# A change to a kernel

A Trainium2 kernel in raw Bass. Each change is traced through the code before it is run; then its result is given, and at the end why.

## The inputs

From the reference program:

~~~python
D_MODEL = 1024
BATCH = 1
SEQ = 256
DEPTH = 1
GRID_W = 64
MEM_LEN = 256
HG_HEADS = 8
HG_DIM = 128
HG_WIDTH = HG_HEADS * HG_DIM
HG_CHUNK = 64
NA_HEADS = 8
NA_DIM = 64
NA_WIDTH = NA_HEADS * NA_DIM
NA_KH = 8
NA_KW = 16
CA_HEADS = 4
CA_DIM = 128
CA_WIDTH = CA_HEADS * CA_DIM
N_BRANCH = 3
D_FF = 2816
CONV_W = 3
EPS = 1e-6
F_FLOOR = 1e-12
MASK_NEG = -1e30
IN_SIZES = (HG_WIDTH,) * 5 + (NA_WIDTH,) * 3 + (CA_WIDTH,) + (D_MODEL,) * N_BRANCH
IN_COLS = sum(IN_SIZES)
DEPTH_2 = 2
N_MIXERS = 2
N_RWKV_LAYERS = (DEPTH_2 + 1) // 2
N_GMLP_LAYERS = DEPTH_2 // 2
N_MEM = 256
RWKV_HEAD = 64
RWKV_HEADS = D_MODEL // RWKV_HEAD
LORA_DECAY = 64
LORA_AAA = 64
LORA_GATE = 160
GN_EPS = 64e-5
GMLP_CHUNK = 128
GMLP_WIDTH = 2 * D_MODEL
GMLP_GROUP_DIM = 128
GMLP_GROUPS = GMLP_WIDTH // GMLP_GROUP_DIM
XATTN_HEADS = 4
XATTN_HEAD_DIM = D_MODEL // XATTN_HEADS
RMS_EPS = 1e-6
_drawn_inputs = setup_inputs
def setup_inputs(seed=0):
    out = dict(first_inputs(seed))
    for name, value in second_inputs(seed + 1).items():
        if name != "x":
            out[name + "_2"] = value
    return out
def setup_inputs(seed=0):
    import zlib
    import numpy as np
    out = dict(_drawn_inputs(seed))
    spreads = {}
    factors = {'norm_mix': 3.487,
     'hg_gnorm': 4.847,
     'na_rpb': 3.557,
     'mem_norm': 8.0,
     'conv_b': 5.129,
     'mem_norm_2': 6.436,
     'xattn_norm_2': 8.0,
     'rwkv_w1_2': 4.467,
     'rwkv_w2_2': 4.595,
     'rwkv_k_k_2': 3.447,
     'rwkv_ln_b_2': 8.0,
     'gmlp_v_norm_2': 6.969,
     'ffn2_norm_2': 3.661,
     'gmlp_b_s_2': 2.883}
    for name, (base, spread) in spreads.items():
        noise = np.random.default_rng([zlib.crc32(name.encode()), seed]).standard_normal(out[name].shape)
        drawn = base * np.exp(spread * noise) if base else spread * noise
        out[name] = __import__('jax').numpy.asarray(drawn.astype(out[name].dtype))
    for name, factor in factors.items():
        out[name] = (out[name] * factor).astype(out[name].dtype)
    return out
~~~

## The kernel

This version passes the check below. Parts that the changes do not touch are left out, as marked.

~~~python
from contextlib import ExitStack
import numpy as np
import concourse.bass as bass
from concourse import mybir
F32 = mybir.dt.float32
F32R = mybir.dt.float32r
I32 = mybir.dt.int32
ALU = mybir.AluOpType
ACT = mybir.ActivationFunctionType
AX = mybir.AxisListType.X
P = 128
D = 1024
KT = D // P
T = 256
# ... lines 15 to 29 left out
LEVELS = (32, 16, 8, 4, 2, 1)
# ... lines 31 to 36 left out
COL_EPS, COL_GN_EPS = 40, 41
PARAMS = [
    ("norm_mix", 8), ("norm_ffn", 8), ("norm_final", 8), ("mem_norm", 8), ("hg_lb_logits", 16),
    ("hg_gnorm", 1), ("conv_w", 132), ("conv_b", 44), ("mem_norm_2", 8), ("ffn1_norm_2", 16),
# ... lines 41 to 44 left out
PCOL = {}
_at = 0
for _name, _n in PARAMS:
# ... lines 48 to 53 stand in the diff
C_RESET = 128 * len(CONSTS)
C_WINDOW = C_RESET + T
N_CONST = C_WINDOW + NA_COLS
SEGMENTS = [
    ("mem_k", 2, 2), ("mem_v", 2, 2), ("w_in", 40, 40), ("na_o", 4, 2), ("ca_o", 4, 2), ("hg_o", 4, 4),
    ("w_out", 4, 4), ("ffn0", 22, 33), ("ffn1", 22, 33), ("rw_r", 4, 4), ("rw_k", 4, 4), ("rw_v", 4, 4),
    ("lora", 0, 3), ("rw_o", 4, 4), ("mem2_k", 4, 4), ("mem2_v", 4, 4), ("xq0", 4, 4), ("xo0", 4, 4),
    ("ffn2", 22, 33), ("ffn3", 22, 33), ("gm_u", 8, 8), ("gm_v", 8, 8), ("gm_o", 4, 8),
    ("xq1", 4, 4), ("xo1", 4, 4), ("ffn4", 22, 33),
# ... lines 63 to 69 left out
N_BLK = _blk
OPERAND = {n: i for i, n in enumerate(
    ["mem", "mix0", "hg", "merged", "ffn0", "ffn1", "rw0", "rw1", "rw2", "rw3", "rw4", "rw5", "lora", "rw_o", "mem2",
# ... lines 73 to 79 stand in the diff
consts_in x_in mem_in mem2_in bias_in rows_in out_done piece_done high_done low_done op_high op_low u_evac
att_low zero_row inner_zero hidden_made hidden_high att_high att_gates norm_sq norm_part acc_done norm_sum
norm_var norm_std norm_out x_up gate_ready gate_scaled hidden_ready conv_mid gelu_ready dve_chain pool_chain
att_scores att_max att_exp att_prob att_turned att_turned_sb att_out lb_zero lb_exp bias_ready conv_done
hg_sig hg_silu hg_floor hg_log rw_kk rw_zero lora_mm gm_vvar hg_expo hg_exp hg_gh hg_keys hg_sc hg_kept hg_av
# ... lines 85 to 91 stand in the diff
class Link:
    def __init__(self, eng, sem):
        self.eng, self.sem, self.n, self.iv = eng, sem, 0, 0
# ... lines 95 to 103 left out
def build(nc, a):
    ctx = ExitStack()
    with ctx:
        def sb(name, shape):
            return ctx.enter_context(nc.sbuf_tensor(name, shape, F32))
        t = Bag()
        def both(name, pages=1):
            at = -(-nc.sbuf_base // 32) * 32
            plain = sb(name, [P, pages * FP])
# ... lines 113 to 115 left out
        t.x = sb("x", [P, FP])
# ... lines 117 to 119 left out
        t.raw = [sb(f"raw{i}", [P, 2048]) for i in range(RAW_SLOTS)]
        t.wh = [ctx.enter_context(nc.sbuf_tensor(f"wh{i}", [P, 1024], F32R)) for i in range(PIECE_SLOTS)]
        t.wl = [ctx.enter_context(nc.sbuf_tensor(f"wl{i}", [P, 1024], F32R)) for i in range(PIECE_SLOTS)]
# ... lines 123 to 129 stand in the diff
        t.pc = sb("pc", [P, KT * NCH])
        t.zrow = ctx.enter_context(nc.sbuf_tensor("zrow", [P, P], mybir.dt.bfloat16))
        t.ps = ctx.enter_context(nc.psum_tensor("ps", [P, 8, 512], F32))
# ... lines 133 to 136 left out
        def _(sp):
            load_program(sp, a, t, s)
# ... lines 139 to 152 left out
def par(t, name, i=0, n=1):
    c = PCOL[name] + i
    return t.param[:, c:c + n]
def tiles(ap, n=KT):
    return ap.rearrange("p (n t) -> p n t", n=n)
def load_program(sp, a, t, s):
    def load(n, slot, first=False):
        if not first:
            sp.wait_ge(s["low_done"], n * 2 - 2)
# ... lines 162 to 168 stand in the diff
    sp.dma_start(t.x[:], a.x_t).then_inc(s["x_in"], 16)
    for row in range(T // NA_COLS):
        part = slice(NA_COLS * (1 - row % 2), NA_COLS * (2 - row % 2))
        dst = t.page[14 + row // 2][part, :].rearrange("p (h r c) -> p h r c", h=NA_H, r=4)
        for h in range(NA_H):
            sp.dma_start(dst[:, h], a.bias_window(h, row)).then_inc(s["bias_in"], 16)
    rounds = N_BLK // RAW_SLOTS
    with sp.Fori(1, rounds) as i:
# ... lines 177 to 180 left out
def tensor_program(pe, t, s):
    ps = t.ps
    def split_mm(out, w, act, start, stop, weights_move=False):
        for q, (x, y) in enumerate(((0, 0), (0, 1), (1, 0))):
            left, right = (act[y], w[x]) if weights_move else (w[x], act[y])
            mm = pe.matmul(out, left, right, start=start and q == 0, stop=stop and q == 2, skip_group_check=True)
# ... lines 187 to 194 left out
    def up_block(n, bank, b, act, name=None):
# ... lines 196 to 207 left out
    def token_block(n, bank, b, act, name=None):
# ... lines 209 to 229 left out
    def project(seg, act, first=0, n=4, groups=1, token=False, name=None):
# ... lines 231 to 244 left out
    def norm_sum(name):
        for hf in range(2):
# ... lines 247 to 252 stand in the diff
        def down(step, blk, buf):
            pe.wait_ge(s["hidden_ready"], step + (f * FIT + 1))
            hid = hidden_parts(t, buf)
            for k in range(2):
                w = piece(blk, k)
                for j in range(KT):
                    mm = split_mm(ps[:, 4 + j // 2, (j % 2) * T:(j % 2 + 1) * T], [x[:, j * P:(j + 1) * P] for x in w],
                                  [x[:, k * T:(k + 1) * T] for x in hid], start=False, stop=False)
# ... lines 261 to 266 stand in the diff
            pe.wait_ge(s["zero_row"], 1)
        for bank in range(4, 8):
            pe.matmul(ps[:, bank, :], t.zrow[:, :], t.zrow[:, 0:1].broadcast_to([P, 512]), start=True, stop=True,
                      skip_group_check=True)
# ... lines 271 to 288 left out
    def attention(g0, heads, q, k, v, kcs, dcs, dst_rows, bias=None):
        def scores(g):
# ... lines 291 to 293 left out
            for qb in range(TB):
                if bias:
                    pe.matmul(ps[:, 4 + g % 2, qb * 256:(qb + 1) * 256], cst(t, "flip"), bias(h, qb),
                              start=True, stop=False, skip_group_check=True)
                for c in range(kcs):
                    mm = pe.matmul(ps[:, 4 + g % 2, qb * 256:(qb + 1) * 256], q(h, c)[:, qb * P:(qb + 1) * P],
                                   k(h, c), start=c == 0 and not bias, stop=c == kcs - 1, skip_group_check=bool(bias))
# ... lines 301 to 326 left out
    pe.wait_ge(s["consts_in"], 32)
    norm_sum("mem")
    mem_parts = (t.page_r[2], t.page_r[1])
    project("mem_k", mem_parts, n=2, name="mem")
    norm_sum("mix0")
    project("mem_v", mem_parts, n=2, token=True)
    project("w_in", norm_parts, name="mix0")
# ... lines 334 to 353 left out
    for i, (level, hh) in enumerate(HG_STEPS):
# ... lines 355 to 361 left out
        pe.wait_ge(s["hg_gh"], i + 1)
# ... lines 363 to 376 left out
    pe.wait_ge(s["hg_kept"], len(HG_STEPS))
    for h in range(HG_H):
        for qb in range(TB):
            for b in range(TB):
                kept = (t.page[14] if b == qb else t.page[15])[:, (h * 2 + b) * P:(h * 2 + b + 1) * P]
                mm = pe.matmul(ps[:, 4 + h // 2, (h % 2) * T + qb * P:(h % 2) * T + (qb + 1) * P],
                               t.page[1][:, b * D + h * HG_D:b * D + (h + 1) * HG_D], kept, start=b == 0, stop=b == 1)
# ... lines 384 to 387 left out
        pe.matmul(ps[:, q, :], cst(t, "ones"), t.page[6][:, q * 512:(q + 1) * 512],
                  start=True, stop=True).then_inc(s["hg_var"], 1)
# ... lines 390 to 396 stand in the diff
        project(seg, mix_parts(t, i), name=f"rw{i}")
    b = BLK["lora"]
# ... lines 399 to 403 left out
    for bank, i, w in ((4, 3, [[x[:, 0:P] for x in y] for y in first]),
                       (5, 4, [[x[:, 0:P] for x in y] for y in first]),
                       (6, 5, [[x[:, P:] for x in y] for y in first]),
                       (7, 5, [[x[:, k * P:(k + 1) * P] for k in range(KT)] for x in gate2])):
# ... lines 408 to 507 left out
        page = base[c // 4]
# ... lines 509 to 513 left out
    for n_ in range(NCH):
# ... lines 515 to 531 left out
        for c in range(KT):
            for e in range(2):
                cols = slice(c * P + e * RW_D, c * P + (e + 1) * RW_D)
                mm = pe.matmul(ps[po, 2 + c // 4, (c % 4) * P + e * CH:(c % 4) * P + (e + 1) * CH],
                               mat(RW_TT(t), c, e, b)[:, po], rhs[:, cols], start=True, stop=True,
                               skip_group_check=True)
# ... lines 538 to 596 left out
    memory_attention(0, "x0")
    ffn(2, "ffn2", "ffn2")
    ffn(3, "ffn3", "ffn3")
    norm_sum("mix2")
    operand("mix2")
    project("gm_u", norm_parts, groups=2)
    project("gm_v", norm_parts, groups=2, token=True)
    pe.wait_ge(s["gm_mask"], 1)
    for q in range(8):
        if q < 2:
            pe.wait_ge(s["gm_vout"], 1)
        else:
            pe.wait_ge(s["gm_mixed"], q - 1)
# ... lines 610 to 614 left out
        mm.then_inc(s["gm_mix"], 1)
# ... lines 616 to 630 left out
    memory_attention(1, "x1")
    ffn(4, "ffn4", "ffn4")
    norm_sum("fin2")
# ... lines 634 to 640 left out
def last_down(f):
    return BLK[f"ffn{f}"] + 3 * FIT - 1
# ... lines 643 to 648 left out
HG_STEPS = [(level, hh) for level in (64, *LEVELS, 128, "same") for hh in range(2)]
# ... lines 650 to 658 left out
def inv_buf(t, c):
    buf = t.sq[:, :] if c % 2 == 0 else t.work[:, :]
# ... lines 661 to 666 stand in the diff
    return t.page[8], t.page[9]
def RW_RBT(t):
# ... lines 669 to 675 left out
def norm_table(t, s):
    x, h, seg = t.x[:, :], t.h[:, :], SEG
    up = lambda n, f: (s["x_up"], 4 * f + 2, 2)
    rows = {
# ... lines 680 to 687 stand in the diff
        "ffn2": (x, (s["u_evac"], seg["xo0"] + 2, 2), ("ffn2_norm_2", 0), h),
        "ffn3": (x, (s["x_up"], 8 + 2, 2), ("ffn1_norm_2", 8), h),
        "mix2": (x, (s["x_up"], 12 + 2, 2), ("mix_norm_2", 8), h),
        "x1": (x, (s["u_evac"], seg["gm_o"] + 2, 2), ("xattn_norm_2", 8), h),
        "ffn4": (x, (s["u_evac"], seg["xo1"] + 2, 2), ("ffn2_norm_2", 8), h),
        "fin2": (x, (s["x_up"], 16 + 2, 2), ("final_norm_2", 0), h),
    }
    return rows
def NORM_HIGH(t, name):
    return {"mem": t.page_r[2], "mem2": t.page_r[4]}.get(name, t.sq_r)
def NORM_LOW(t, name):
    return {"mem": t.page_r[1], "mem2": t.page_r[3]}.get(name, t.h_r)
def scalar_program(act, a, t, s):
    ps = t.ps
# ... lines 702 to 714 left out
    def highs(seg, first=0, n=4):
# ... lines 716 to 722 left out
    def norm_squares(name, dst, halves=(0, 1)):
        i = NORM[name]
# ... lines 725 to 727 left out
        for hf in halves:
            act.wait_ge(sem, first + step * hf)
            c = slice(hf * 1024, (hf + 1) * 1024)
            f(dst[:, c], src[:, c], ACT.Square).then_inc(s["norm_sq"], 1)
    def log_root(dst, src, scale, col, var_read):
        f(dst, src, ACT.Ln, scale=scale, bias=t.stat[:, col:col + 1]).then_inc(s[var_read], 1)
    def norm_root(name):
        act.wait_ge(s["norm_sum"], NORM[name] + 1)
        log_root(t.rstd[:], ps[:, 4, 0:T], 1.0 / D, COL_EPS, "norm_var")
        act.wait_ge(s["norm_var"], NORM[name] + 1)
        f(t.rstd[:], t.rstd[:], ACT.Exp, scale=-0.5).then_inc(s["norm_std"], 1)
# ... lines 739 to 744 stand in the diff
            high(prev)
# ... lines 746 to 751 stand in the diff
                c = slice(k * T, (k + 1) * T)
                ins = f(t.sq_r[:, c], src[:, c], ACT.Copy, scale=par(t, gain[0], gain[1] + k))
# ... lines 754 to 759 left out
    def take(n, bank, b, dst, func=ACT.Copy):
# ... lines 761 to 765 left out
    def take_run(seg, page, first=0, n=4, func=ACT.Copy):
# ... lines 767 to 770 left out
    def take_groups(seg, page0, first, groups, func=ACT.Copy):
# ... lines 772 to 778 left out
    def take_tokens(seg, region, width, first=0, n=4, func=ACT.Copy):
# ... lines 780 to 783 left out
    def attention(g0, heads, scale, cols, dst, chores=()):
        def exp(g):
# ... lines 786 to 789 left out
            for qb in range(TB):
                src = ps[:, 4 + g % 2, qb * 256:(qb + 1) * 256]
                ins = f(buf[:, qb * 256:(qb + 1) * 256], src, ACT.Exp, bias=t.stat[:, st + 2 + qb:st + 3 + qb],
                        scale=scale, accum_out=t.stat[:, st + 4 + qb:st + 5 + qb])
# ... lines 794 to 808 left out
    norm_squares("mem", t.sq)
# ... lines 810 to 812 left out
    norm_root("mem")
    norm_squares("mix0", t.sq)
    act.wait_ge(s["lb_zero"], 1)
    f(t.lb[:, 16:32], t.lb[:, 0:16], ACT.Exp).then_inc(s["lb_exp"], 1)
    take_run("mem_k", t.page[10], n=2)
    norm_root("mix0")
    take_tokens("mem_v", t.page[10][:, 1024:2048], 512, n=2)
    take_run("w_in", t.page[0])
    take_tokens("w_in", t.page[1], D, first=4)
# ... lines 822 to 825 left out
    for src, dst in ((2, 11), (3, 12)):
        f(t.page[dst], t.page[src], ACT.Sigmoid).then_inc(s["hg_sig"], 1)
        f(t.page[src], t.page[src], ACT.Sigmoid, scale=-1.0).then_inc(s["hg_sig"], 1)
# ... lines 829 to 831 left out
    def forget_log(i):
        act.wait_ge(s["hg_floor"], i + 1)
        f(t.page[11 + i], t.page[11 + i], ACT.Ln).then_inc(s["hg_log"], 1)
# ... lines 835 to 841 left out
    for i, (level, hh) in enumerate(HG_STEPS):
        if level != "same":
            act.wait_ge(s["hg_expo"], i + 1)
            buf = t.page[13] if i % 2 == 0 else t.page[6]
            f(buf, buf, ACT.Exp).then_inc(s["hg_exp"], 1)
# ... lines 847 to 854 left out
    for q in range(4):
        c = slice(q * 512, (q + 1) * 512)
        act.wait_ge(s["hg_av"], q + 1)
        f(t.page[5][:, c], ps[:, 4 + q, :], ACT.Copy, scale=HG_D ** -0.5).then_inc(s["hg_o"], 1)
        act.wait_ge(s["hg_o"], q + 1)
        f(t.page[6][:, c], t.page[5][:, c], ACT.Square).then_inc(s["hg_sq"], 1)
    for q in range(4):
        act.wait_ge(s["hg_var"], q + 1)
        log_root(t.page[2][:, q * 512:(q + 1) * 512], ps[:, q, :], 1.0 / HG_D, COL_EPS, "hg_varsb")
    for q in range(4):
        act.wait_ge(s["hg_varsb"], q + 1)
        c = slice(q * 512, (q + 1) * 512)
        f(t.page[2][:, c], t.page[2][:, c], ACT.Exp, scale=-0.5).then_inc(s["hg_std"], 1)
# ... lines 868 to 871 left out
    def hidden_high(fi, st, k):
        act.wait_ge(s["hidden_made"], st + (fi * FIT + 1))
        f(hidden_parts(t, k)[0], t.work[:, k * 512:(k + 1) * 512], ACT.Copy).then_inc(s["hidden_high"], 1)
    def ffn(fi, seg, early, late, prev=None, end=lambda *step: None):
# ... lines 876 to 882 stand in the diff
        end(0, 0, 0, True)
        def two_steps(i, first=False):
# ... lines 885 to 895 left out
        if fi == 0:
            two_steps(0, first=True)
        last = trips - 1 if fi == N_FFN - 1 else trips
        with act.Fori(int(fi == 0), last) as i:
# ... lines 900 to 902 left out
    cw, cb = PCOL["conv_w"] + 44, PCOL["conv_b"]
    def conv_middle(st, tile, k, half):
        act.wait_ge(s["u_evac"], st * 2 + (SEG["ffn0"] + half + 1))
        for j in (2 * half, 2 * half + 1):
            col = tile + (j % 2 + FF // P * (j // 2))
            if isinstance(col, int):
                w, bias = t.param[:, cw + col:cw + col + 1], t.param[:, cb + col:cb + col + 1]
            else:
                w, bias = t.param[:, bass.ds(col + cw, 1)], t.param[:, bass.ds(col + cb, 1)]
            ins = f(t.page[k][:, j * T:(j + 1) * T], t.page[13][:, k * 1024 + j * T:k * 1024 + (j + 1) * T],
                    ACT.Identity, scale=w, bias=bias)
# ... lines 914 to 918 left out
    def conv_up(st, tile, k, first):
        conv_middle(st, tile, k, 1)
        act.wait_ge(s["conv_done"], st + 1)
# ... lines 922 to 935 stand in the diff
            operand_high(f"rw{step}", t.page[1 + step], t.page_r[10 + step],
                         lambda q: act.wait_ge(s["rw_mix"], 4 * step + q + 1))
# ... lines 938 to 948 left out
        ins = f(t.work[:, (2 + j) * T:(3 + j) * T], ps[:, 6 + j, 0:T], ACT.Sigmoid)
# ... lines 950 to 952 left out
    for which, name in ((0, "rwkv_w0_2"), (1, "rwkv_a0_2")):
# ... lines 954 to 957 left out
        for j in range(KT):
            ins = f(t.page[11 + which][:, j * T:(j + 1) * T], ps[:, 4 + j // 2, (j % 2) * T:(j % 2 + 1) * T],
                    ACT.Sigmoid, bias=par(t, name, j))
# ... lines 961 to 968 left out
    f(t.page[3], t.page[3], ACT.Exp, scale=-RATE).then_inc(s["rw_exp"], 1)
    f(t.page[4], t.page[2], ACT.Exp, scale=RATE).then_inc(s["rw_exp"], 1)
    f(t.page[10], t.page[2], ACT.Exp, scale=-RATE).then_inc(s["rw_exp"], 1)
    for q in range(4):
        act.wait_ge(s["rw_kkfloor"], q + 1)
        f(t.h[:, q * 512:(q + 1) * 512], t.h[:, q * 512:(q + 1) * 512], ACT.Ln).then_inc(s["rw_kkln"], 1)
    for q in range(4):
        act.wait_ge(s["rw_kkln"], q + 1)
        f(t.h[:, q * 512:(q + 1) * 512], t.h[:, q * 512:(q + 1) * 512], ACT.Exp,
          scale=-0.5).then_inc(s["rw_kkvar"], 1)
# ... lines 979 to 982 left out
    for q in range(12):
# ... lines 984 to 986 left out
        f(dst[:, b * D + half * 512:b * D + (half + 1) * 512], ps[:, 4 + q % 4, :], ACT.Copy).then_inc(s["rw_t_sb"], 1)
# ... lines 988 to 992 left out
    for n_ in range(NCH):
        po = slice(CH * (n_ % 2), CH * (n_ % 2 + 1))
        act.wait_ge(s["rw_rhs"], n_ + 1)
        f(t.page[5][po, 512:1024], ps[po, 1, :], ACT.Copy, scale=-1.0).then_inc(s["rw_rhs_sb"], 1)
# ... lines 997 to 1013 left out
    for q in range(4):
        c = slice(q * 512, (q + 1) * 512)
        act.wait_ge(s["rw_varsb"], q + 1)
        f(t.page[2][:, c], t.page[2][:, c], ACT.Exp, scale=-0.5).then_inc(s["rw_std"], 1)
    operand_high("rw_o", t.page[7], t.page_r[10], lambda q: act.wait_ge(s["rw_out"], q + 1))
# ... lines 1019 to 1024 left out
    def memory_attention(i, prev=None):
        late_norm(f"x{i}", prev)
        highs(f"xq{i}", n=1)
        norm_root(f"x{i}")
# ... lines 1029 to 1033 left out
    swiglu(2, "ffn2", BLK["xo0"] + 3)
    swiglu(3, "ffn3", last_down(2))
    norm("mix2", last_down(3))
# ... lines 1037 to 1044 left out
    for b in range(TB):
        ins = f((t.sq, t.work)[b][:, :], t.page[2 + b], ACT.Square, accum_out=t.stat[:, 16 + b:17 + b])
    ins.then_inc(s["gm_vnorm"], 1)
    act.wait_ge(s["gm_vvar"], 1)
    f(t.stat[:, 18:20], t.stat[:, 18:20], ACT.Sqrt).then_inc(s["gm_vstd"], 1)
    for page in range(2):
        operand_high(f"gm{page}", t.page[7 + page], t.page_r[10 + page],
                     lambda q: act.wait_ge(s["gm_mixed"], 4 * page + q + 1))
    highs("gm_o", n=7)
    memory_attention(1, BLK["gm_o"] + 7)
    swiglu(4, "ffn4", BLK["xo1"] + 3)
    norm("fin2")
    act.wait_ge(s["norm_out"], KT * len(PLAIN))
    act.dma_start(a.out, t.h[:, :]).then_inc(s["out_done"], 16)
    act.wait_ge(s["out_done"], 16)
def vector_program(dve, t, s):
    ps = t.ps
    norms = norm_table(t, s)
    link = Link(dve, s["dve_chain"])
    ts, tt, stt = dve.tensor_scalar, dve.tensor_tensor, dve.scalar_tensor_tensor
# ... lines 1065 to 1074 left out
    def lows(seg, first=0, n=4):
# ... lines 1076 to 1086 left out
    def norm_parts(name, squares, halves=(0, 1)):
        for hf in halves:
            dve.wait_ge(s["norm_sq"], 2 * NORM[name] + hf + 1)
            dve.tensor_reduce(t.work[:, (2 + hf) * T:(3 + hf) * T],
                              squares[:, hf * 1024:(hf + 1) * 1024].rearrange("p (k t) -> p t k", k=4), AX,
                              ALU.add).then_inc(s["norm_part"], 1)
    def norm_scale(name):
        src, _, gain, dst = norms[name]
        dve.wait_ge(s["norm_std"], NORM[name] + 1)
        for k in range(KT):
            c = slice(k * T, (k + 1) * T)
            stt(dst[:, c], src[:, c], par(t, gain[0], gain[1] + k), t.rstd[:],
                ALU.mult, ALU.mult).then_inc(s["norm_out"], 1)
        if name in OPERAND:
            operand_low(name, dst, NORM_HIGH(t, name), NORM_LOW(t, name))
    def norm(name, prev=None):
        norm_parts(name, t.sq)
        if prev is not None:
            low(prev)
# ... lines 1106 to 1111 stand in the diff
                c = slice(k * T, (k + 1) * T)
                ins = stt(t.h_r[:, c], src[:, c], par(t, gain[0], gain[1] + k), t.sq_r[:, c].bitcast(F32),
                          ALU.mult, ALU.subtract)
# ... lines 1115 to 1122 left out
    def scaled(out, in_, n):
        return tt(out.rearrange("p (n t) -> p n t", n=n), in_,
                  t.rstd[:, :].unsqueeze(1).broadcast_to([P, n, T]), ALU.mult)
    def residual(seg, first=0, n=4, then=None):
        for k in range(first, first + n):
# ... lines 1128 to 1134 left out
            tt(t.x[:, c], ps[:, n_ % BANKS, :], t.x[:, c], ALU.add).then_inc(s["u_evac"], 1)
            if then and k == 3:
                late_quarters(then, (2,))
    def ffn_residual(f_, scale, then=None):
        for q in range(4):
            c = slice(q * 512, (q + 1) * 512)
            dve.wait_ge(s["acc_done"], 4 * f_ + q + 1)
            stt(t.x[:, c], ps[:, 4 + q, :], scale, t.x[:, c], ALU.mult, ALU.add).then_inc(s["x_up"], 1)
            if then and q:
                late_quarters(then, (q - 1,))
    def attention(g0, heads, scale, cols, dst, chores=()):
        def pre(g):
# ... lines 1147 to 1149 left out
            link(dve.tensor_reduce(t.stat[:, st:st + 2], src, AX, ALU.max))
            ts(t.stat[:, st + 2:st + 4], t.stat[:, st:st + 2], -scale, None,
# ... lines 1152 to 1157 left out
        for g in range(g0, g0 + heads):
# ... lines 1159 to 1162 left out
            link(dve.reciprocal(t.stat[:, st + 6:st + 8], t.stat[:, st + 4:st + 6]))
            for qb in range(TB):
                c = slice(qb * 256, (qb + 1) * 256)
                ins = ts(buf[:, c], buf[:, c], t.stat[:, st + 6 + qb:st + 7 + qb], None, ALU.mult)
# ... lines 1167 to 1172 left out
    norm_parts("mem", t.sq)
    for b in range(-AHEAD, 0):
        low(b)
    dve.wait_ge(s["consts_in"], 32)
    logits = par(t, "hg_lb_logits", 0, 16)
    tt(t.lb[:, 0:16], logits, logits, ALU.subtract).then_inc(s["lb_zero"], 1)
    norm_scale("mem")
    dve.wait_ge(s["lb_exp"], 1)
    link(dve.reciprocal(t.lb[:, 32:48], t.lb[:, 16:32]))
    link(tt(t.lb[:, 16:32], t.lb[:, 16:32], t.lb[:, 32:48], ALU.mult))
    link(tt(t.lb[:, 0:16], t.lb[:, 16:32], t.lb[:, 16:32], ALU.subtract))
    link(ts(t.lb[:, 0:16], t.lb[:, 0:16], 0.0, 1.0, ALU.max, ALU.min))
    link(ts(t.lb[:, 16:32], t.lb[:, 0:16], -1.0, 1.0, ALU.mult, ALU.add))
    norm_parts("mix0", t.sq)
    lows("mem_k", n=2)
    norm_scale("mix0")
# ... lines 1189 to 1228 left out
        seg, gate = (("na_o", 8), ("ca_o", 9))[m // 2]
# ... lines 1230 to 1239 left out
    def expo(i):
# ... lines 1241 to 1248 left out
        if level == 128:
# ... lines 1250 to 1259 left out
            tt(eh[:, :, 0], cb[:, :, 0], tb(1), ALU.add)
            dve.tensor_copy(eh[:, :, 1], cb[:, :, 1])
            dve.tensor_copy(eh[:, :, 2], cf[:, :, 2])
            tt(eh[:, :, 3], cf[:, :, 3], tf(2), ALU.add).then_inc(s["hg_expo"], 1)
# ... lines 1264 to 1267 left out
        lastf = cf[:, :, 0, level - 1:level].broadcast_to([P, n, level])
        firstb = cb[:, :, 1, 0:1].broadcast_to([P, n, level])
# ... lines 1270 to 1277 left out
    def decayed(i):
        level, hh = HG_STEPS[i]
        half = slice(hh * 1024, (hh + 1) * 1024)
        eg, eh = hg_buf(t, i)
        if level == "same":
            dve.wait_ge(s["hg_sc"], i - 1)
            tt(eg, t.page[2][:, half], t.page[3][:, half], ALU.add).then_inc(s["hg_gh"], 1)
            return
        dve.wait_ge(s["hg_exp"], i + 1)
        tt(eh, eh, t.page[0][:, half], ALU.mult).then_inc(s["hg_gh"], 1)
    def keep(i):
        level, hh = HG_STEPS[i]
        half = slice(hh * 1024, (hh + 1) * 1024)
        bank = 4 + 2 * (i % 2)
# ... lines 1292 to 1295 left out
        else:
            mask = cst(t, "ident" if level == "same" else f"pair{level}").bitcast(I32)
            dve.copy_predicated(t.page[14][:, half].rearrange("p (n c) -> p n c", n=8),
                                mask.unsqueeze(1).broadcast_to([P, 8, P]),
# ... lines 1300 to 1302 left out
    for i in range(len(HG_STEPS)):
        if i + 1 < len(HG_STEPS):
# ... lines 1305 to 1315 left out
    keep(len(HG_STEPS) - 1)
    for q in range(4):
        c = slice(q * 512, (q + 1) * 512)
        dve.wait_ge(s["hg_std"], q + 1)
        link(tt(t.page[5][:, c], t.page[5][:, c], t.page[2][:, c], ALU.mult))
        stt(t.page[5][:, c], t.page[5][:, c], par(t, "hg_gnorm"), t.page[4][:, c],
            ALU.mult, ALU.mult).then_inc(s["hg_out"], 1)
    operand_low("hg", t.page[5], t.page_r[6], t.page_r[5])
    for k in range(4):
# ... lines 1325 to 1330 left out
        tt(t.page[10][:, c], t.page[10][:, c], t.work[:, c], ALU.add).then_inc(s["merged"], 1)
    operand_low("merged", t.page[10], t.page_r[11], t.page_r[10])
    residual("w_out", then="ffn0")
    def hidden(fi, st, k, make):
        if not isinstance(st, int) or st >= 2:
            dve.wait_ge(s["piece_done"], st * 6 + (2 * BLK[f"ffn{fi}"] - 2))
        make(t.work[:, k * 512:(k + 1) * 512])
# ... lines 1338 to 1350 stand in the diff
            for k in range(2):
                r = b + 2 + 3 * k
# ... lines 1353 to 1361 left out
        last = trips - 1 if fi == N_FFN - 1 else trips
        with dve.Fori(0, last - 1) as i:
            link.loop(i, 2 * links)
            two_steps(i + 1)
        link.end(last - 1)
        if last < trips:
            two_steps(last)
    def conv_scale(st, k, half):
        dve.wait_ge(s["piece_done"], 2 * BLK["ffn0"] + 2 + 2 * half if isinstance(st, int) and st == 0
                    else st * 6 + (2 * BLK["ffn0"] + 2 * half))
        scaled(t.page[13][:, k * 1024 + half * 512:k * 1024 + (half + 1) * 512],
               ps[:, (SEG["ffn0"] + 2 * k + half) % BANKS, :].rearrange("p (n t) -> p n t", n=2),
               2).then_inc(s["u_evac"], 1)
    def conv_taps(st, tile, k, half):
        dve.wait_ge(s["conv_mid"], st * 2 + (half + 1))
        for tap in (0, 2):
            for j in (2 * half, 2 * half + 1):
                col = tile + (j % 2 + FF // P * (j // 2)) + (PCOL["conv_w"] + 44 * tap)
                w = t.param[:, col:col + 1] if isinstance(col, int) else t.param[:, bass.ds(col, 1)]
# ... lines 1381 to 1383 left out
                ins = stt(o, i_, w, o, ALU.mult, ALU.add)
            link(ins)
# ... lines 1386 to 1390 left out
    def conv_hidden(st, k):
        dve.wait_ge(s["gelu_ready"], st + 1)
# ... lines 1393 to 1400 stand in the diff
            dve.wait_ge(s["piece_done"], 2 * b + 2 if isinstance(st, int) and st == 0
                        else st * 6 + 2 * b)
            scaled(t.work[:, 1024 + k * 512:1536 + k * 512],
                   ps[:, (n0 + 2 * k) % BANKS, :].rearrange("p (n t) -> p n t", n=2), 2).then_inc(s["gate_scaled"], 1)
        def step(st, tile, k):
            gate = t.work[:, 1024 + k * 512:1536 + k * 512]
            dve.wait_ge(s["gate_ready"], st + ((fi - 1) * FIT + 1))
            link(scaled(gate, gate.rearrange("p (n t) -> p n t", n=2), 2))
            def make(out):
                dve.wait_ge(s["piece_done"], 2 * b + 4 if isinstance(st, int) and st == 0 else st * 6 + (2 * b + 2))
                tt(out, ps[:, (n0 + 2 * k + 1) % BANKS, :], gate, ALU.mult).then_inc(s["hidden_made"], 1)
                dve.wait_ge(s["hidden_made"], st + (fi * FIT + 1))
                dve.sem_inc(s["u_evac"], 2)
# ... lines 1414 to 1420 stand in the diff
    tt(d3[:, :, 1:T], h3[:, :, 0:T - 1], h3[:, :, 1:T], ALU.subtract)
    link(ts(d3[:, :, 0:1], h3[:, :, 0:1], -1.0, None, ALU.mult))
    link(dve.memset(t.work[64:P, 0:T], 0.0))
    dve.memset(t.work[0:64, T:2 * T], 0.0).then_inc(s["inner_zero"], 1)
    for step in RW_ORDER:
# ... lines 1426 to 1429 left out
        for k in range(KT):
            c = slice(k * T, (k + 1) * T)
            ins = stt(t.page[1 + step][:, c], t.page[0][:, c], par(t, "rwkv_mu_2", 8 * mu + k), t.h[:, c],
                      ALU.mult, ALU.add)
# ... lines 1434 to 1439 left out
    for k in range(KT):
        c = slice(k * T, (k + 1) * T)
        ins = ts(t.page[1][:, c], t.page[8][:, c], par(t, "rwkv_k_k_2", k), None, ALU.mult)
# ... lines 1443 to 1445 left out
    for k in range(KT):
        c = slice(k * T, (k + 1) * T)
        ins = dve.tensor_tensor_scan(t.page[2][:, c], reset, t.page[11][:, c], 0.0, ALU.mult, ALU.add)
    link(ins)
# ... lines 1450 to 1454 left out
    for k in range(KT):
        c = slice(k * T, (k + 1) * T)
        ins = ts(t.page[14][:, c], t.page[12][:, c], 1.0, par(t, "rwkv_k_a_2", k), ALU.subtract, ALU.mult)
    link(ins)
    for k in range(KT):
        c = slice(k * T, (k + 1) * T)
        ins = stt(t.page[8][:, c], t.page[14][:, c], 1.0, t.page[8][:, c], ALU.add, ALU.mult)
    link(ins)
# ... lines 1463 to 1465 left out
        ins = tt(t.page[1][:, c], t.page[1][:, c], t.h[:, c], ALU.mult)
    link(ins)
    link(tt(t.page[5], t.page[1], t.page[12], ALU.mult))
    dve.wait_ge(s["lora_out"], 3)
    for k in range(KT):
        c = slice(k * T, (k + 1) * T)
        ins = stt(t.work[:, c], t.page[7][:, c], par(t, "rwkv_r_k_2", k), t.page[8][:, c], ALU.mult, ALU.mult)
# ... lines 1473 to 1484 left out
        ins = tt(t.page[0][:, c], ps[:, q, :], t.page[9][:, c], ALU.mult)
# ... lines 1486 to 1489 left out
        bank = 2 * (q % 2)
# ... lines 1491 to 1493 left out
    def mask(name):
        return cst(t, name).unsqueeze(1).unsqueeze(1).broadcast_to([P, 2, 2, P])
# ... lines 1496 to 1538 left out
    for q in range(4):
        c = slice(q * 512, (q + 1) * 512)
        dve.wait_ge(s["rw_mean"], q + 1)
        stt(t.page[8][:, c], ps[:, q, :], -1.0 / RW_D, t.page[8][:, c], ALU.mult, ALU.add).then_inc(s["rw_cent"], 1)
    for q in range(4):
        c = slice(q * 512, (q + 1) * 512)
        dve.wait_ge(s["rw_std"], q + 1)
# ... lines 1546 to 1552 left out
        tt(t.page[7][:, c], t.page[8][:, c], t.page[13][:, c], ALU.mult).then_inc(s["rw_out"], 1)
    operand_low("rw_o", t.page[7], t.page_r[10], t.page_r[7])
    norm_parts("mem2", t.sq)
    residual("rw_o", 0, 2)
    norm_scale("mem2")
# ... lines 1558 to 1560 left out
    def memory_attention(i, then, prev=None):
        late_norm(f"x{i}", prev)
        lows(f"xq{i}", n=1)
        dve.wait_ge(s["norm_std"], NORM[f"x{i}"] + 1)
# ... lines 1565 to 1574 left out
    memory_attention(0, "ffn2")
    swiglu(2, "ffn2", BLK["xo0"] + 3, "ffn3")
    swiglu(3, "ffn3", last_down(2))
    norm("mix2", last_down(3))
    dve.wait_ge(s["rows_in"], 48)
    cols = lambda ap: ap.rearrange("p (g c) -> p g c", g=GM_G)
    tt(cols(t.page[4]), cols(t.page[9]), cst(t, "causal").unsqueeze(1).broadcast_to([P, GM_G, P]),
       ALU.mult).then_inc(s["gm_mask"], 1)
    low_groups("gm_u", 0, 2)
    low_groups("gm_v", 0, 2)
    dve.wait_ge(s["gm_vnorm"], 1)
    link(ts(t.stat[:, 18:20], t.stat[:, 16:18], 1.0 / GM_W, EPS, ALU.mult, ALU.add))
    dve.reciprocal(t.stat[:, 18:20], t.stat[:, 18:20]).then_inc(s["gm_vvar"], 1)
    dve.wait_ge(s["gm_vstd"], 1)
    for b in range(TB):
        ins = stt(t.page[2 + b], t.page[2 + b], t.stat[:, 18 + b:19 + b], t.page[6], ALU.mult, ALU.mult)
    ins.then_inc(s["gm_vout"], 1)
    for q in range(8):
        dve.wait_ge(s["gm_mix"], q + 1)
        tmp = t.work[:, (q % 2) * 512:(q % 2 + 1) * 512]
        bias = t.page[5][:, q * 256:(q + 1) * 256].rearrange("p (g c) -> p g c", g=2)
        ins = tt(tmp.rearrange("p (g b c) -> p g b c", g=2, b=2),
                 ps[:, 4 + q % 2, :].rearrange("p (g b c) -> p g b c", g=2, b=2),
                 bias.unsqueeze(2).broadcast_to([P, 2, 2, P]), ALU.add)
        link(ins)
        tt(t.pages[:, 7 * FP + q * 512:7 * FP + (q + 1) * 512], tmp, t.pages[:, q * 512:(q + 1) * 512],
           ALU.mult).then_inc(s["gm_mixed"], 1)
    for page in range(2):
        operand_low(f"gm{page}", t.page[7 + page], t.page_r[10 + page], t.page_r[7 + page])
    for q in range(4):
# ... lines 1605 to 1607 left out
        tt(t.x[:, c], ps[:, (SEG["gm_o"] + q) % BANKS, :], t.x[:, c], ALU.add).then_inc(s["u_evac"], 1)
    late_quarters("x1", (0, 1, 2))
    memory_attention(1, "ffn4", BLK["gm_o"] + 7)
    swiglu(4, "ffn4", BLK["xo1"] + 3)
    norm("fin2")
def pool_program(pool, t, s):
    for col, value in ((COL_EPS, EPS), (COL_GN_EPS, GN_EPS)):
        pool.memset(t.stat[:, col:col + 1], value)
    pool.memset(t.zrow[:], 0.0).then_inc(s["zero_row"], 1)
    pool.wait_ge(s["consts_in"], 32)
    pool.wait_ge(s["bias_in"], 16 * 4 * NA_H)
    for page in (14, 15):
        table = t.page[page].rearrange("p (n c) -> p n c", c=NA_COLS)
        window = t.const[:, C_WINDOW:C_WINDOW + NA_COLS].unsqueeze(1).broadcast_to([P, 32, NA_COLS])
        pool.tensor_tensor(table, table, window, ALU.add).then_inc(s["pool_chain"], 1)
        pool.wait_ge(s["pool_chain"], page - 13)
        pool.tensor_scalar(t.page[page], t.page[page], NA_D ** 0.5, None, ALU.mult).then_inc(s["bias_ready"], 1)
    for i, (level, hh) in enumerate(HG_STEPS):
        if level == "same":
            continue
        half = slice(hh * 1024, (hh + 1) * 1024)
        v = lambda ap: ap.rearrange("p (g two m) -> p g two m", two=2, m=level)
        eg = v(hg_buf(t, i)[0])
# ... lines 1631 to 1636 stand in the diff
                q, buf = inv_at(c, lv), inv_buf(t, c)
                if lv == 0:
                    pool.wait_ge(s["rw_m_sb"], 3 * c + 1)
# ... lines 1640 to 1643 left out
                pool.tensor_tensor(v(buf.lm), v(buf.lt), cst(t, f"upper{m}").unsqueeze(1).broadcast_to([P, 4, P]),
# ... lines 1645 to 1678 left out
def ffn_blocks(up, down):
    a, b = k_blocks(up[:, :FF]), k_blocks(up[:, FF:])
    c = list(down.reshape(FIT, 2, P, D).transpose(0, 2, 1, 3).reshape(FIT, P, 2 * D))
# ... lines 1682 to 1685 left out
def weight_stream(i):
# ... lines 1687 to 1691 left out
    lora_b = [np.concatenate([g1p.reshape(KT, P, P).transpose(1, 0, 2).reshape(P, D), np.concatenate([w2, a2], 0)], 1)]
    g2p = np.pad(g2, ((0, 2 * P - g2.shape[0]), (0, 0)))
    lora_c = [np.concatenate([g2p[:P], g2p[P:]], 1)]
    gm_o = k_blocks(i["gmlp_w_o_2"][0][:D]), k_blocks(i["gmlp_w_o_2"][0][D:])
    kv, kv2, uv = i["w_mem_kv"][0], i["mem_w_kv_2"], i["gmlp_w_uv_2"][0]
    up1, down1, up2, down2 = (i[n] for n in ("ffn1_w_in_2", "ffn1_w_out_2", "ffn2_w_in_2", "ffn2_w_out_2"))
    parts = {
        "mem_k": k_blocks(kv[:, :512]), "mem_v": k_blocks(kv[:, 512:]), "w_in": k_blocks(i["w_in"][0]),
        "na_o": half_blocks(i["w_na_o"][0]), "ca_o": half_blocks(i["w_ca_o"][0]), "hg_o": k_blocks(i["w_hg_o"][0]),
        "w_out": k_blocks(i["w_out"][0]), "ffn0": ffn_blocks(i["w_up"][0], i["w_down"][0]),
        "ffn1": ffn_blocks(up1[0], down1[0]), "ffn2": ffn_blocks(up2[0], down2[0]),
        "ffn3": ffn_blocks(up1[1], down1[1]), "ffn4": ffn_blocks(up2[1], down2[1]),
        "rw_r": k_blocks(rkv[:, :D]), "rw_k": k_blocks(rkv[:, D:2 * D]), "rw_v": k_blocks(rkv[:, 2 * D:]),
        "lora": lora_a + lora_b + lora_c, "rw_o": k_blocks(i["rwkv_w_o_2"][0]),
        "mem2_k": k_blocks(kv2[:, :D]), "mem2_v": k_blocks(kv2[:, D:]),
# ... lines 1707 to 1741 left out
    a.stream, a.params, a.consts, a.mix_weights = (ap[f"in_{n}"] for n in ("stream", "params", "consts", "gmlp_w"))
# ... lines 1743 to 1748 left out
~~~

## The check

Each version is built for the chip and then run in the instruction-level simulator with its race detector on. The run must end, and the outputs must be finite and agree with the reference within bounds. A version can fail by a data race, a semaphore race, a deadlock, NaN or inf, wrong values, a read of memory that it has not written, or a refusal by the build. The simulator fills memory that was never written with NaN and refuses most reads of bytes that still belong to an earlier tile. The race detector takes semaphore waits and drains, with what follows from them, as order. Queue order serves between TensorE's matmuls and transposes, except in the row-tile case below; on another engine it does not order a compute instruction's write after an earlier compute instruction's read, whatever the distance. It also counts as data races, when nothing orders them, two engines on one PSUM bank and 32-partition quadrant, reads included; two matmuls from different row tiles of one tiling mode into one bank and quadrant; and two Pool instructions in which different Q7 cores both read or both write the same 16 partitions, the cores being counted from each operand's start partition. A wait on an engine's compute instruction covers its earlier compute instructions. Most reads of SBUF or PSUM bytes last written under another tensor's name are refused, padding included.

## Change 1, to the kernel above

~~~diff
--- before.py
+++ after.py
@@ -48,6 +48,7 @@
     PCOL[_name] = _at
     _at += _n
 N_PARAM = _at
+PCOL["gain_fin"] = N_PARAM
 CONSTS = ["ident", "flip", "ones", "head_ones"] + [f"pair{m}" for m in LEVELS] + [f"upper{m}" for m in LEVELS] + [
     "lower1", "strict", "incl", "causal"]
 CCOL = {name: 128 * i for i, name in enumerate(CONSTS)}
@@ -73,7 +74,7 @@
      "x0", "ffn2", "ffn3", "mix2", "gm0", "gm1", "x1", "ffn4"])}
 RW_ORDER = [0, 1, "b0", "b1", 2, "b2", "b3", 3, "b4", "b5", 4, "b6", "b7", 5, "b8", "b9", "b10", "b11"]
 NORM = {n: i for i, n in enumerate(
-    ["mem", "mix0", "ffn0", "fin0", "ffn1", "mix1", "mem2", "x0", "ffn2", "ffn3", "mix2", "x1", "ffn4", "fin2"])}
+    ["mem", "mix0", "ffn0", "ffn1", "mix1", "mem2", "x0", "ffn2", "ffn3", "mix2", "x1", "ffn4", "fin2"])}
 LATE = ("ffn0", "ffn1", "x0", "ffn2", "ffn3", "x1", "ffn4")
 PLAIN = {n: i for i, n in enumerate(n for n in NORM if n not in LATE)}
 SEM_NAMES = """
@@ -85,7 +86,7 @@
 hg_o hg_sq hg_var hg_varsb hg_std hg_out merged lora_mid lora_out rw_mix rw_act rw_kk2 rw_kksum rw_kkfloor
 rw_kkln rw_kkvar rw_bonus_in rw_bonus_sum rw_cum rw_exp rw_dec rw_t rw_t_sb rw_m rw_m_sb rw_lm rw_y rw_y_sb
 rw_z rw_z_sb rw_rhs rw_rhs_sb rw_u rw_u_sb rw_ds rw_s rw_yt rw_yt_sb rw_mean rw_cent rw_sq rw_var rw_varsb
-rw_std rw_out gm_vnorm gm_vstd gm_vout gm_mask gm_mix gm_mixed
+rw_std rw_out fin_gain fin_log fin_inv fin_log2 fin_logs fin_std gm_vnorm gm_vstd gm_vout gm_mask gm_mix gm_mixed
 """.split()
 class Bag:
     pass
@@ -123,7 +124,7 @@
         t.pages, t.page_r = both("pages", N_PAGES)
         t.page = [t.pages[:, i * FP:(i + 1) * FP] for i in range(N_PAGES)]
         t.const = sb("const", [P, N_CONST])
-        t.param = sb("param", [P, N_PARAM])
+        t.param = sb("param", [P, N_PARAM + 2 * KT])
         t.rstd = sb("rstd", [P, T])
         t.stat = sb("stat", [P, 48])
         t.lb = sb("lb", [P, 48])
@@ -162,7 +163,7 @@
         src = a.stream[n] if isinstance(n, int) else a.stream[bass.ds(n, 1)].rearrange("a p n -> p (a n)")
         sp.dma_start(t.raw[slot][:], src).then_inc(s["raw_in"][slot], 16)
     sp.dma_start(t.page[0], a.mem_t).then_inc(s["mem_in"], 16)
-    sp.dma_start(t.param[:], a.params).then_inc(s["consts_in"], 16)
+    sp.dma_start(t.param[:, 0:N_PARAM], a.params).then_inc(s["consts_in"], 16)
     sp.dma_start(t.const[:], a.consts).then_inc(s["consts_in"], 16)
     for n in range(RAW_SLOTS):
         load(n, n, first=True)
@@ -247,6 +248,13 @@
             pe.wait_ge(s["norm_part"], 2 * NORM[name] + hf + 1)
             mm = pe.matmul(ps[:, 4, 0:T], cst(t, "ones"), t.work[:, (2 + hf) * T:(3 + hf) * T], start=hf == 0, stop=hf == 1)
         mm.then_inc(s["norm_sum"], 1)
+    def first_norm_sum(name):
+        pe.wait_ge(s["fin_gain"], 3)
+        pe.wait_ge(s["norm_sq"], 2 * NORM[name] + 2)
+        for k in range(KT):
+            mm = pe.matmul(ps[:, 5, 0:T], t.page[3][:, k * P:(k + 1) * P], t.page[12][:, k * T:(k + 1) * T],
+                           start=k == 0, stop=k == KT - 1)
+        mm.then_inc(s["fin_gain"], 1)
     norm_parts = (t.sq_r, t.h_r)
     def ffn(f, seg, name):
         n, b = SEG[seg], BLK[seg]
@@ -261,6 +269,8 @@
                 mm.then_inc(s["piece_done"], 1)
         up_block(n, n % BANKS, b, norm_parts, name)
         norm_sum(name)
+        if f == 1:
+            first_norm_sum(name)
         up_block(n + 1, (n + 1) % BANKS, b + 1, norm_parts)
         pe.wait_ge(s["norm_var"], NORM[name] + 1)
         if f == 0:
@@ -390,7 +400,6 @@
     project("hg_o", (t.page_r[6], t.page_r[5]), name="hg")
     project("w_out", (t.page_r[11], t.page_r[10]), name="merged")
     ffn(0, "ffn0", "ffn0")
-    norm_sum("fin0")
     ffn(1, "ffn1", "ffn1")
     norm_sum("mix1")
     for i, seg in enumerate(("rw_r", "rw_k", "rw_v")):
@@ -661,6 +670,8 @@
     parts = Bag()
     parts.lt, parts.lm, parts.x, parts.y = (buf[:, i:i + 512] for i in range(0, 2048, 512))
     return parts
+def fin_tiles(t):
+    return tuple(t.page[4][:, i * T:(i + 1) * T] for i in range(5))
 def stack(pages, c):
     return pages[c // 4][:, (c % 4) * 512:(c % 4 + 1) * 512]
 def RW_MT(t):
@@ -680,8 +691,7 @@
         "mem": (t.page[0], (s["mem_in"], 16, 0), ("mem_norm", 0), t.page[1]),
         "mix0": (x, (s["x_in"], 16, 0), ("norm_mix", 0), h),
         "ffn0": (x, (s["u_evac"], seg["w_out"] + 2, 2), ("norm_ffn", 0), h),
-        "fin0": (x, (s["x_up"], 2, 2), ("norm_final", 0), x),
-        "ffn1": (x, (s["norm_out"], KT * PLAIN["fin0"] + 4, 4), ("ffn1_norm_2", 0), h),
+        "ffn1": (x, (s["x_up"], 2, 2), ("gain_fin", 0), h),
         "mix1": (x, (s["x_up"], 4 + 2, 2), ("mix_norm_2", 0), h),
         "mem2": (t.page[3], (s["mem2_in"], 16, 0), ("mem_norm_2", 0), t.page[3]),
         "x0": (x, (s["u_evac"], seg["rw_o"] + 2, 2), ("xattn_norm_2", 0), h),
@@ -739,6 +749,18 @@
         if name in OPERAND and name not in LATE:
             operand_high(name, norms[name][3], NORM_HIGH(t, name),
                          lambda q: act.wait_ge(s["norm_out"], KT * PLAIN[name] + 2 * (q + 1)))
+    def joint_root(name):
+        log, inv, var, log2, std = fin_tiles(t)
+        eps = t.stat[:, COL_EPS:COL_EPS + 1]
+        act.wait_ge(s["norm_sum"], NORM[name] + 1)
+        f(log, ps[:, 4, 0:T], ACT.Ln, scale=1.0 / D, bias=eps).then_inc(s["fin_log"], 1)
+        act.wait_ge(s["fin_log"], 1)
+        f(inv, log, ACT.Exp, scale=-1.0).then_inc(s["fin_inv"], 1)
+        f(std, log, ACT.Exp, scale=-0.5).then_inc(s["fin_std"], 1)
+        act.wait_ge(s["norm_var"], NORM[name] + 1)
+        f(log2, var, ACT.Ln, scale=1.0 / D, bias=eps).then_inc(s["fin_log2"], 1)
+        act.wait_ge(s["fin_logs"], 1)
+        f(t.rstd[:], log2, ACT.Exp, scale=-0.5).then_inc(s["norm_std"], 1)
     def norm(name, prev=None):
         norm_squares(name, t.sq)
         if prev is not None:
@@ -746,6 +768,8 @@
         norm_root(name)
     def late_norm(name, prev=None):
         src, (sem, first, step), gain, _ = norms[name]
+        if gain[0] == "gain_fin":
+            act.wait_ge(s["fin_gain"], 1)
         for q in range(4):
             act.wait_ge(sem, first + step // 2 * (q - 1))
             for k in (2 * q, 2 * q + 1):
@@ -876,7 +900,10 @@
         b = BLK[seg]
         late_norm(seg, prev)
         high(b)
-        norm_root(seg)
+        if fi == 1:
+            joint_root(seg)
+        else:
+            norm_root(seg)
         early(0, 0, 0, True)
         high(b + 1)
         late(0, 0, 0, True)
@@ -922,14 +949,13 @@
         f(t.page[k][:, 0:512], t.page[k][:, 0:512], ACT.Gelu_apprx_tanh).then_inc(s["gelu_ready"], 1)
     assert SEG["ffn0"] % 2 == 0
     ffn(0, "ffn0", conv_gate, conv_up, BLK["w_out"] + 3, lambda st, tile, k, first: hidden_high(0, st, k))
-    norm("fin0", last_down(0))
     def swiglu(fi, seg, prev=None):
         def gate(st, tile, k, first):
             act.wait_ge(s["gate_scaled"], st + ((fi - 1) * FIT + 1))
             gate_ = t.work[:, 1024 + k * 512:1536 + k * 512]
             f(gate_, gate_, ACT.Silu).then_inc(s["gate_ready"], 1)
         ffn(fi, seg, gate, lambda st, tile, k, first: hidden_high(fi, st, k), prev)
-    swiglu(1, "ffn1")
+    swiglu(1, "ffn1", last_down(0))
     norm("mix1", last_down(1))
     for step in RW_ORDER:
         if isinstance(step, int):
@@ -1106,6 +1132,8 @@
         norm_scale(name)
     def late_quarters(name, quarters):
         src, _, gain, _ = norms[name]
+        if gain[0] == "gain_fin":
+            dve.wait_ge(s["fin_gain"], 1)
         for q in quarters:
             dve.wait_ge(s["op_high"], 4 * OPERAND[name] + q + 1)
             for k in (2 * q, 2 * q + 1):
@@ -1338,13 +1366,31 @@
         dve.wait_ge(s["hidden_high"], st + (fi * FIT + 1))
         high_, low_ = hidden_parts(t, k)
         tt(low_, t.work[:, k * 512:(k + 1) * 512], high_.bitcast(F32), ALU.subtract).then_inc(s["hidden_ready"], 1)
+    def joint_norm(name):
+        log, inv, var, log2, std = fin_tiles(t)
+        dve.wait_ge(s["fin_inv"], 1)
+        dve.wait_ge(s["fin_gain"], 4)
+        tt(var, ps[:, 5, 0:T], inv, ALU.mult).then_inc(s["norm_var"], 1)
+        dve.wait_ge(s["fin_log2"], 1)
+        tt(log2, log2, log, ALU.add).then_inc(s["fin_logs"], 1)
+    def first_norm():
+        std = fin_tiles(t)[4]
+        dve.wait_ge(s["fin_std"], 1)
+        for k in range(KT):
+            c = slice(k * T, (k + 1) * T)
+            ins = stt(t.x[:, c], t.x[:, c], par(t, "norm_final", k), std, ALU.mult, ALU.mult)
+        link(ins)
     def ffn(fi, seg, early, step, links, prev=None, end=lambda st, k: None):
         b = BLK[seg]
         late_norm(seg, prev)
         low(b)
+        if fi == 1:
+            joint_norm(seg)
         dve.wait_ge(s["norm_std"], NORM[seg] + 1)
         early(0, 0)
         low(b + 1)
+        if fi == 1:
+            first_norm()
         step(0, 0, 0)
         end(0, 0)
         def two_steps(i):
@@ -1393,8 +1439,7 @@
         hidden(0, st, k, lambda out: tt(out, t.page[k][:, 0:512], t.page[k][:, 512:1024],
                                         ALU.mult).then_inc(s["hidden_made"], 1))
     ffn(0, "ffn0", lambda st, k: conv_scale(st, k, 0), conv_step, 4, BLK["w_out"] + 3, conv_hidden)
-    ffn_residual(0, 1.0)
-    norm("fin0", last_down(0))
+    ffn_residual(0, 1.0, "ffn1")
     def swiglu(fi, seg, prev=None, then=None):
         n0, b = SEG[seg], BLK[seg]
         def gate_scale(st, k):
@@ -1414,7 +1459,7 @@
             hidden(fi, st, k, make)
         ffn(fi, seg, gate_scale, step, 1, prev)
         ffn_residual(fi, 0.5, then)
-    swiglu(1, "ffn1")
+    swiglu(1, "ffn1", last_down(0))
     norm("mix1", last_down(1))
     dve.wait_ge(s["norm_out"], KT * (PLAIN["mix1"] + 1))
     h3, d3 = tiles(t.h[:, :]), tiles(t.page[0])
@@ -1631,6 +1676,13 @@
         pool.wait_ge(s["hg_exp"], i + 1)
         pool.tensor_tensor(eg[:, :, 0], eg[:, :, 0], v(t.page[2][:, half])[:, :, 0], ALU.mult)
         pool.tensor_tensor(eg[:, :, 1], eg[:, :, 1], v(t.page[3][:, half])[:, :, 1], ALU.mult).then_inc(s["hg_keys"], 1)
+    gains, squares = par(t, "gain_fin", 0, KT), par(t, "gain_fin", KT, KT)
+    pool.tensor_tensor(gains, par(t, "norm_final", 0, KT), par(t, "ffn1_norm_2", 0, KT), ALU.mult).then_inc(s["fin_gain"], 1)
+    pool.tensor_tensor(squares, par(t, "norm_final", 0, KT), par(t, "norm_final", 0, KT), ALU.mult).then_inc(s["fin_gain"], 1)
+    pool.wait_ge(s["fin_gain"], 2)
+    pool.wait_ge(s["hg_gh"], len(HG_STEPS))
+    pool.tensor_copy(t.page[3][:, 0:KT * P].rearrange("p (k m) -> p k m", k=KT),
+                     squares.unsqueeze(2).broadcast_to([P, KT, P])).then_inc(s["fin_gain"], 1)
     for c0 in range(0, KT, 2):
         for lv in range(len(LEVELS) - 1):
             for c in (c0, c0 + 1):
~~~

### Trace

1. Hunks in order.
- `PCOL["gain_fin"] = N_PARAM`: columns past the loaded parameters.
- `NORM` drops `fin0`; `PLAIN` follows.
- Six new `fin_*` semaphores: `fin_gain`, `fin_log` and the rest.
- `t.param` grows by 16 fp32 columns; its DMA is cut to `0:N_PARAM`.
- PE: `first_norm_sum`, bank 5, pages 3 and 12; called when `f == 1`; `norm_sum("fin0")` removed.
- `fin_tiles`: five 256-column tiles of page 4.
- `norm_table`: `ffn1` gated by `x_up` 2, step 2, gain `gain_fin`.
- ACT: `joint_root`, a `fin_gain` wait in `late_norm`, `norm("fin0")` removed, `swiglu(1)` gets `last_down(0)`.
- DVE: matching wait, `joint_norm`, `first_norm`, `ffn_residual(0, 1.0, "ffn1")`, the same `prev`.
- Pool: gains, squares, and a broadcast into page 3.

2. Arithmetic. Old: x1 = x·std·gf, then h = x1·rstd1·g1. New: `log` = ln(ms+eps), `inv` = exp(-log), `std` = exp(-log/2). Bank 5 holds the sum of gf²x², since page 3 column k·128+m holds gf²[p,k] for every m. `var` is bank 5 times `inv`, the sum of x1². `log2` = ln(var/D+eps), plus `log`, and exp(-0.5·) gives std·rstd1. `late_quarters` forms x·gf·g1, and `scaled` applies `t.rstd` afterwards. `first_norm` sets x = x·gf·std, which `ffn_residual(1, 0.5)` needs. The algebra is equal.

3. Indices. `NORM`: mem 0, mix0 1, ffn0 2, ffn1 3, mix1 4. `first_norm_sum` waits `norm_sq` 8, the second half of ffn1. `norm_var` 4 now comes from DVE instead of ACT. Could another increment meet it? ACT's three came earlier, and its next, for mix1, follows its own wait on `norm_var` 4, so only DVE's can be fourth. `norm_std` 4 still comes once from ACT. `norm_out` has eight fewer, and readers use `PLAIN[...]` or `len(PLAIN)`. `x_up` stays four per FFN, so mix1's 6 still holds.

4. `fin_gain`. Pool adds 1 (gains), 2 (squares), waits 2, then adds 3 (copy). PE waits 3 and adds 4. ACT and DVE wait 1: could squares meet it before gains? Both are on Pool, which the Trainium skill's GPSIMD page describes as FIFO per core, and both start at partition 0, so each core finishes its share of gains before squares. The check lets a wait on an engine's compute instruction cover its earlier compute instructions. DVE's wait for 4 can be met only by PE.

5. Gain reads. Pool has done `wait_ge(consts_in, 32)`, so `norm_final` and `ffn1_norm_2` are loaded. Columns N_PARAM to N_PARAM+15 are written only by Pool, under the name `param`; the DMA no longer spans them. The operands are SBUF and legal for Pool.

6. Page 3 overwrite. Earlier readers are DVE's "same" steps and Pool's own `hg_keys` products. `HG_STEPS` has 9·2 = 18 entries, and `hg_gh` 18 covers DVE's final read. Pool's own read before its write needs more than queue order. `decayed(17)` waits `hg_sc` 16, so score steps 0 to 15 are done; step 15 consumes the key that `hg_keys` announces. PE's wait for it sits in unprinted lines, but the scores need those keys, so the path back to Pool runs through it. Later printed writers of page 3 are in RWKV, mem2 and gMLP, after ffn1. `hidden_parts` is not printed; whether it uses page 3 or 4 is undecided here.

7. Page 12. PE reads it as the squares of x. The `norm_squares` call within `late_norm` lies in left-out lines; `t.sq` holds the high part and `t.h` the low part, so the squares must lie elsewhere. That page 12 is the place cannot be shown. Printed later writers (rw operands, lora sigmoids) come after ffn1, and PE's read is ordered before them by `fin_gain` 4.

8. Bank 5. Is the ffn0 accumulator read out before `first_norm_sum` writes? `norm_squares` waits 2+2·hf, so the second half follows `x_up` 4, after DVE's reads of banks 4 to 7. PE waits `norm_sq` 8, which closes it. Next, zeroing: PE zeroes banks 4 to 7 after `norm_var` 4. DVE's increment is on the read of bank 5 itself and follows `fin_inv`, which follows `fin_log`, the read of bank 4. Both are finished. During ACT's read of bank 4, PE writes bank 5, which DVE reads only after `fin_gain` 4. The fp32 operands are SBUF, the output is 256 columns in one bank, and `start` is set only at k = 0.

9. Late quarters at the ffn0/ffn1 seam. ACT waits 2+(q-1): `x_up` 1, 2, 3, 4 for q = 0..3, each the increment for that 512-column quarter. DVE waits `op_high` before reading x, so its own write is ordered through ACT. In `ffn_residual`, q = 1 calls quarter 0 after `x_up` reached 2, so ACT can supply it. Overwriting `sq_r` and `h_r` follows `x_up` 1, hence `acc_done`, hence PE's last up blocks. `prev` keeps the `last_down(0)` split; formerly it too came after the `x_up` waits, so that move makes no new cycle.

10. Cycle through `joint_*`. ACT: `high(b)`, log, inv, std, wait `norm_var`, log2, wait `fin_logs`, rstd. DVE: `low(b)`, wait `fin_inv` and `fin_gain` 4, var, wait `fin_log2`, add, wait `norm_std`. PE: `up_block(n)`, `norm_sum`, `first_norm_sum`, then block n+1. `fin_gain` 3 needs only HG steps. Each wait's supplier precedes it; no cycle appears. Is `log` visible to DVE's add? `fin_log2` is a later ACT increment. The in-place `log2` follows ACT's write through the same wait. Page 4's earlier reader, the `hg_out` product, is far behind `x_up`.

11. `first_norm` writes x in place. ACT's reads of x precede `fin_std` on ACT. DVE's own quarter reads come before `norm_part` or feed PE's up block; either leads to `norm_sum`, `fin_log` and `fin_std`, which DVE waits on. `link(ins)` orders the result before the residual. The link is issued outside the Fori, so `2 * links` per trip is unaffected.

12. Space grows by 64 bytes per partition; the slot counts are left out, so no total can be formed.

13. Weighing. No printed line yields a fault. The riskiest access is `first_norm_sum` into bank 5, closed by `pe.wait_ge(s["norm_sq"], 2 * NORM[name] + 2)` before and DVE's `norm_var` increment after. What remains is unseen: where the late squares go, and whether the hidden buffers touch pages 3 or 4. A clash there would be a data race, a refused read or wrong values. The forecast is a pass.

Verdict before the run: it passes the check (chance of passing: 81 in 100).

### Result

The version passed the check. It also gave the right result on a Trainium2 chip.

## Why change 1 passed

A near version failed with a data race:

~~~text
PsumBankConflict: PSUM bank conflict (core 0): Activation READ(ps) and the earlier PE WRITE(ps) both use PSUM bank 4, partitions 0-31, and nothing orders them: the earlier instruction is PE instruction #4632 and engine Activation is only synchronized with PE instructions through #4624.
Prior Instruction I-3480 :  PE Matmult out=[dt.float32@ps_set+2304:[[4096, 128], [1, 256]]] in=[dt.float32@pages_set+26368:[[32768, 128], [1, 256]], dt.float32@pages_set+7040:[[32768, 128], [1, 128]]] start_tensor_calc=False stop_tensor_calc=True tile_size=(128, 128) tile_position=(0, 0)  update:S[fin_gain]++1
[cut]
~~~

From that version to this one:

~~~diff
--- before.py
+++ after.py
@@ -253,6 +253,6 @@
         pe.wait_ge(s["norm_sq"], 2 * NORM[name] + 2)
         for k in range(KT):
-            mm = pe.matmul(ps[:, 4, T:2 * T], t.page[3][:, k * P:(k + 1) * P], t.page[12][:, k * T:(k + 1) * T],
-                           start=False, stop=k == KT - 1, skip_group_check=True)
+            mm = pe.matmul(ps[:, 5, 0:T], t.page[3][:, k * P:(k + 1) * P], t.page[12][:, k * T:(k + 1) * T],
+                           start=k == 0, stop=k == KT - 1)
         mm.then_inc(s["fin_gain"], 1)
     norm_parts = (t.sq_r, t.h_r)
@@ -1371,5 +1371,5 @@
         dve.wait_ge(s["fin_inv"], 1)
         dve.wait_ge(s["fin_gain"], 4)
-        tt(var, ps[:, 4, T:2 * T], inv, ALU.mult).then_inc(s["norm_var"], 1)
+        tt(var, ps[:, 5, 0:T], inv, ALU.mult).then_inc(s["norm_var"], 1)
         dve.wait_ge(s["fin_log2"], 1)
         tt(log2, log2, log, ALU.add).then_inc(s["fin_logs"], 1)
~~~

The easiest place to break was the bank that receives the second sum. `joint_root` reads the first sum with `f(log, ps[:, 4, 0:T], ACT.Ln, ...)` after waiting only on `norm_sum`. On PE, `first_norm_sum` comes after `norm_sum(name)` and signals through `fin_gain`, for which ACT waits only up to 1, a Pool increment. So ACT's read and these eight matmuls have no order between them.

The line that keeps this safe is `pe.matmul(ps[:, 5, 0:T], ...)`: the matmuls write another bank. The near version wrote `ps[:, 4, T:2 * T]`. Its columns were disjoint from the read, but the message names an Activation read and the PE write with `S[fin_gain]++1` on bank 4, partitions 0-31, with Activation synchronized with PE only through #4624 while the write is #4632, eight instructions later. The likely reader is that `ACT.Ln` line; the message does not print it.

The deciding rule, from the check and the PSUM page, goes by bank and quadrant, not by address. Bank 5 is itself free: PE waits `norm_sq` 8, which follows `x_up` 4, and DVE reads it after `fin_gain` 4. The zeroing of banks 4 to 7 waits for `norm_var` 4, DVE's increment on that read.

The trace in hindsight. The forecast was right. Step 8 decided it: "During ACT's read of bank 4, PE writes bank 5" is the fact that separates this version from the failing one. The step did not say that the two accesses are unordered, so that the bank alone protects them, and step 13 closed bank 5 by waits instead.

Step 6's list of page 3's earlier readers is incomplete: ACT's two `ACT.Sigmoid` lines also read that page, before the HG steps, which does not change the outcome. The recount agrees: `norm_sq` 8, `norm_var` 4, `x_up` 4, `fin_gain` 4, 18 HG steps, 64 added bytes.

Step 7 (page 12 as the place of the squares), step 6 (the unprinted PE wait on `hg_keys`, and `hidden_parts`) and step 12 (the space total) rested on left-out lines. The pass settles them for the simulator. The right result on the chip also supports the squares' place and the space.

To carry over. When a change adds a matmul group beside a sum that another engine reads, check the PSUM bank and quadrant of both, not the columns: an unordered pair needs different banks or quadrants, or else an order such as a wait.
